# A change to a kernel

A Trainium2 kernel in Tile. Each change is traced through the code before it is run; then its result is given, and at the end why.

## The inputs

From the reference program:

~~~python
D_MODEL = 1024
BATCH = 1
SEQ = 256
DEPTH = 2
HEAD_DIM = 64
N_HEADS = D_MODEL // HEAD_DIM
MOBA_HEADS = N_HEADS // 2
DIL_HEADS = N_HEADS - MOBA_HEADS
MOBA_BLOCK = 256
MOBA_TOPK = 3
MOBA_QCHUNK = 16
DIL_PAIRS = ((128, 1), (512, 4), (2048, 16))
DIL_BLOCK = 128
NSA_HEADS = N_HEADS
NSA_GROUPS = 4
NSA_HPG = NSA_HEADS // NSA_GROUPS
NSA_CMP_LEN = 32
NSA_CMP_STRIDE = 16
NSA_CMP_HIDDEN = 2 * HEAD_DIM
NSA_SEL_BLOCK = 64
NSA_SEL_TOPN = 16
NSA_WINDOW = 512
NSA_WIN_BLOCK = 128
NSA_QCHUNK = 32
NSA_FORCE = 1.0e6
REL_BUCKETS = 32
REL_MAX_DIST = 2048
FFN_HIDDEN = -((-8 * D_MODEL) // (3 * 256)) * 256
PLE_DIM = 256
N_EVEN = (DEPTH + 1) // 2
N_ODD = DEPTH // 2
RMS_EPS = 1e-6
ATTN_SCALE = HEAD_DIM ** -0.5
F32 = jnp.float32
N_HEADS_2 = 8
N_KV_HEADS = 2
ATTN_WIDTH = N_HEADS_2 * HEAD_DIM
KV_WIDTH = N_KV_HEADS * HEAD_DIM
WINDOW = 128
BLOCK = 128
ROPE_DIM = HEAD_DIM // 4
ROPE_THETA = 500000.0
CONV_WIDTH = D_MODEL - ATTN_WIDTH
CONV_K = 3
N_EXPERT_GROUPS = 4
def setup_inputs(seed=0):
    out = dict(first_inputs(seed))
    for name, value in second_inputs(seed + 1).items():
        if name != "x":
            out[name + "_2"] = value
    return out
def setup_inputs(seed=0):
    import zlib
    import numpy as np
    out = dict(_drawn_inputs(seed))
    spreads = {}
    factors = {'norm_mix': 5.418,
     'norm_ffn': 2.821,
     'norm_ple': 8.0,
     'qn_moba': 8.0,
     'kn_moba': 8.0,
     'qn_dil': 8.0,
     'kn_dil': 8.0,
     'qn_nsa': 8.0,
     'kn_cmp': 8.0,
     'kn_slc': 8.0,
     'kn_win': 8.0,
     'cmp_k_pos': 7.999,
     'cmp_k_b1': 8.0,
     'cmp_k_b2': 8.0,
     'cmp_v_b1': 8.0,
     'cmp_v_b2': 5.48,
     'attn_sink_2': 8.0,
     'norm_attn_out_2': 4.325,
     'norm_conv_out_2': 4.967,
     'norm_ffn_2': 3.546,
     'b_router_group_2': 5.258,
     'b_router_expert_2': 4.737,
     'norm_final_2': 2.731}
    for name, (base, spread) in spreads.items():
        noise = np.random.default_rng([zlib.crc32(name.encode()), seed]).standard_normal(out[name].shape)
        drawn = base * np.exp(spread * noise) if base else spread * noise
        out[name] = jnp.asarray(drawn.astype(out[name].dtype))
    for name, factor in factors.items():
        out[name] = (out[name] * factor).astype(out[name].dtype)
    return out
~~~

## The kernel

This version passes the check below. Parts that the changes do not touch are left out, as marked.

~~~python
import math
from contextlib import ExitStack
import numpy as np
import concourse.bass as bass
import concourse.tile as tile
from concourse import mybir
from concourse._compat import with_exitstack
F32 = mybir.dt.float32
F32R = mybir.dt.float32r
BF16 = mybir.dt.bfloat16
I32 = mybir.dt.int32
AF = mybir.ActivationFunctionType
# ... lines 13 to 26 left out
def _constants():
    p = np.arange(128)
    t = np.arange(S).reshape(2, 128).T
# ... lines 30 to 60 left out
def _cols(a):
    return a.reshape(-1, 128).T
# ... lines 63 to 128 left out
class Split:
    def __init__(self, nc, ring, size):
        self.nc, self.ring, self.size = nc, ring, size
        self.jobs, self.at, self.made, self.free, self.low, self.pools = [], {}, {}, [], [], []
        self.second = nc.vector
# ... lines 134 to 140 left out
    def make(self, spare=0):
# ... lines 142 to 161 left out
        self.low.append((self.second, vl, src, vh, key if last else None))
# ... lines 163 to 181 left out
class Side:
    def __init__(self):
        self.jobs = []
    def later(self, n, fn):
        self.jobs.append([n, None, fn])
    def spawn(self, gen):
        self.step([0, gen, None])
    def step(self, job):
# ... lines 190 to 193 left out
        try:
            job[0] = next(gen)
# ... lines 196 to 198 left out
    def tick(self):
        now, self.jobs = self.jobs, []
        for job in now:
            job[0] -= 1
            if job[0] <= 0:
                self.step(job)
            else:
                self.jobs.append(job)
    def drain(self):
        while self.jobs:
            self.tick()
@with_exitstack
def tile_kernel(ctx: ExitStack, tc: tile.TileContext, x, out, cat, sat, stop=None):
# ... lines 212 to 229 left out
    side = Side()
# ... lines 231 to 266 left out
        def __init__(self, gain, to=None, low=None):
# ... lines 268 to 381 left out
    with ExitStack() as c1:
# ... lines 383 to 393 left out
        def plan_rows(name, w, nk, blocks=None):
            n1 = int(w.shape[1])
            for b in blocks or range((n1 + 511) // 512):
# ... lines 397 to 408 left out
                                  2 * q + 2 == kk)
        def plan_chunks(name, w, c2):
            ring.add((name, "t", c2), [(0, (2, 1024), w[256 * c2:256 * c2 + 256, :].rearrange("(k p) n -> p k n", p=128))])
            for s2 in range(2):
                split.add((name, 2 * c2 + s2), (name, "t", c2), lambda t, s2=s2: t[:, 1024 * s2:1024 * s2 + 1024], s2 == 1)
        def plan_rest(i):
            plan_rows(f"pp{i}", x["w_ple_proj"][i], 2)
            n = F // 128
            for j2 in range(n // 2):
                for nm in ("gate", "up"):
                    w = x["w_ffn_" + nm][i]
                    ring.add((nm, i, j2), [(0, (8, 256), w[:, 256 * j2:256 * j2 + 256].rearrange("(k p) n -> p k n", p=128))])
                ring.add(("d", i, j2), [(0, (2, 1024), x["w_ffn_down"][i][256 * j2:256 * j2 + 256, :].rearrange("(k p) n -> p k n", p=128))])
            def down(j):
                split.add(("d", i, j), ("d", i, j // 2), lambda t, s2=j % 2: t[:, 1024 * s2:1024 * s2 + 1024], j % 2 == 1)
            for j in range(n):
                for nm in ("gate", "up"):
                    split.add((nm, i, j), (nm, i, j // 2),
                              lambda t, s2=j % 2: t.rearrange("p (k n) -> p k n", k=8)[:, :, 128 * s2:128 * s2 + 128], j % 2 == 1)
                if 0 < j <= n - LATE:
                    down(j - 1)
            for j in range(n - LATE, n):
                down(j)
            plan_rows(f"pg{i}", x["w_ple_gate"][i], 8)
        plan_rows("ab", x["w_in_ab"][0], 8, [0, 1, 3, 4, 2, 5])
        for c2 in range(4):
            plan_chunks("oab", x["w_out_ab"][0], c2)
        plan_rest(0)
        plan_rows("nsa", x["w_in_nsa"][0], 8, [2])
        plan_rows("nsa", x["w_in_nsa"][0], 8, [3])
        for n in "kv":
            ring.add("w1" + n, [(0, (16, 128), x[f"cmp_{n}_w1"][0].rearrange("(j p) n -> p j n", p=128))])
        plan_rows("nsa", x["w_in_nsa"][0], 8, [0, 4])
        ring.add("gates", [(0, (8, 48), x["w_in_nsa"][0][:, 2560:2608].rearrange("(k p) n -> p k n", p=128))])
        split.add("gates", "gates", lambda t: t[:, :384].rearrange("p (k n) -> p k n", k=8), True)
        plan_rows("nsa", x["w_in_nsa"][0], 8, [1])
        for c2 in range(4):
            plan_chunks("onsa", x["w_out_nsa"][0], c2)
        plan_rest(1)
        for l in range(2):
            plan_hybrid(l)
            plan_moe(l)
        def proj(name, b, nq, pair=None, skew=None, mid=None, bank=acc, ahead=True):
            o = [bank(), bank()]
            xh, xl = pair or (XH, XL)
            def piece(q, t):
                vh, vl = split.get((name, b, q), ahead)
                for c in range(2):
                    k = 2 * q + c
                    mm3(o[t], xh[:, t, k], xl[:, t, k], vh[:, c, :], vl[:, c, :], k == 0, k == 2 * nq - 1)
            if skew:
                for t in range(2):
                    for q in range(nq):
                        if q == nq - 1 and t == 0:
                            skew()
                        if q == nq - 1 and t and mid:
                            mid()
                        piece(q, t)
                        if t:
                            split.done((name, b, q))
                        if q % 2:
                            side.tick()
                    yield t, o[t]
                return
            for q in range(nq):
                for t in range(2):
                    piece(q, t)
                split.done((name, b, q))
                side.tick()
            yield 0, o[0]
            yield 1, o[1]
        def proj2(*a, **k):
            return [o for _, o in proj(*a, **k)]
        def head_norm(o, nh, double=False, slow=False):
            ss = small.tile([128, 2, nh], F32, name="hss", tag=f"hss{nh}", bufs=2)
            for t in range(2):
                sq = ptile([128, 512], F32, "sq")
                nc.scalar.activation(sq[:, :64 * nh], o[t][:, :64 * nh], AF.Square)
                nc.vector.tensor_reduce(out=ss[:, t], in_=sq[:, :64 * nh].rearrange("p (h d) -> p h d", h=nh), axis=AX.X, op=ALU.add)
            if slow:
# ... lines 489 to 496 stand in the diff
                w = r[:, t * nh:t * nh + nh].unsqueeze(2).to_broadcast([128, nh, 64])
                if double:
                    for j in range(2):
                        nc.vector.tensor_mul(qn.rearrange("p (h j d) -> p h j d", h=nh, j=2)[:, :, j], v, w)
                else:
                    nc.vector.tensor_mul(qn[:, :64 * nh].rearrange("p (h d) -> p h d", h=nh), v, w)
                res.append(qn)
            return res
        def heads(o, nh, double, dst, scale, slow=False):
            qn = yield from head_norm(o, nh, double, slow)
            yield 0 if slow else 2
            n = int(dst.shape[1])
            for t in range(2):
                pt = wps()
                for c in range(n):
                    nc.tensor.transpose(pt[:, 128 * c:128 * c + 128], qn[t][:, 128 * c:128 * c + 128], ident)
                nc.scalar.activation(dst[:, :, 128 * t:128 * t + 128], pt[:, :128 * n].rearrange("p (c n) -> p c n", c=n), AF.Copy, scale=scale)
                if not (slow and t == 0):
                    yield 0
        def att_scores(sc, qT, kT, hp, kp):
            for lo, qs, n in ((0, slice(128, 256), 256), (256, slice(0, 128), 128)):
                for j in range(2):
                    r = slice(64 * j, 64 * j + 64)
                    nc.tensor.matmul(sc[j][:, lo:lo + n], qT[r, hp, qs], kT[r, kp, 0:n], start=True, stop=True)
        def att_bias(sc, T, hp):
            p = ptile([128, 2, 384], F32, "p", bufs=3)
            m = small.tile([128, 4], F32, name="m", tag="m")
            for j in range(2):
                nc.vector.tensor_tensor_reduce(out=p[:, j, 0:256], in0=sc[j][:, 0:256], in1=T[:, 2 * hp + j, :], scale=1.0,
                                               scalar=-3.0e38, op0=ALU.add, op1=ALU.max, accum_out=m[:, j:j + 1])
                nc.vector.tensor_tensor_reduce(out=p[:, j, 256:384], in0=sc[j][:, 256:384], in1=T[:, 2 * hp + j, 128:256], scale=1.0,
                                               scalar=-3.0e38, op0=ALU.add, op1=ALU.max, accum_out=m[:, 2 + j:3 + j])
            nm = small.tile([128, 4], F32, name="nm", tag="nm")
            nc.vector.tensor_scalar(nm, m, -1.0, None, ALU.mult)
            return p, nm
        def att_exp(p, nm):
            l = small.tile([128, 4], F32, name="l", tag="l")
            for j in range(2):
                nc.scalar.activation(p[:, j, 0:256], p[:, j, 0:256], AF.Exp, bias=nm[:, j:j + 1], accum_out=l[:, j:j + 1])
                nc.scalar.activation(p[:, j, 256:384], p[:, j, 256:384], AF.Exp, bias=nm[:, 2 + j:3 + j], accum_out=l[:, 2 + j:3 + j])
            return l
        def att_scale(p, l, gate):
            r = small.tile([128, 4], F32, name="r", tag="r")
            nc.vector.reciprocal(r, l)
            if gate is not None:
                nc.vector.tensor_mul(r, r, gate)
            for j in range(2):
                nc.vector.tensor_scalar(p[:, j, 0:256], p[:, j, 0:256], r[:, j:j + 1], None, ALU.mult)
                nc.vector.tensor_scalar(p[:, j, 256:384], p[:, j, 256:384], r[:, 2 + j:3 + j], None, ALU.mult)
        def att_transpose(pa, pb, p):
            for j in range(2):
                nc.tensor.transpose(pa[:, 256 * j:256 * j + 128], p[:, j, 256:384], ident)
                nc.tensor.transpose(pa[:, 256 * j + 128:256 * j + 256], p[:, j, 0:128], ident)
            for j in range(2):
                nc.tensor.transpose(pb[:, 128 * j:128 * j + 128], p[:, j, 128:256], ident)
        def att_take(pa, pb):
            ta = ptile([128, 2, 256], F32, "ta", tag="qn", bufs=4)
            tb = ptile([128, 2, 128], F32, "tb", bufs=3)
            nc.scalar.copy(ta, pa.rearrange("p (j n) -> p j n", j=2))
            nc.vector.tensor_copy(tb, pb[:, 0:256].rearrange("p (j n) -> p j n", j=2))
            return ta, tb
        def att_values(o, ta, tb, v, first, last):
            for j in range(2):
                nc.tensor.matmul(o[64 * j:64 * j + 64, :], v[0][j], ta[:, j, :], start=first, stop=False, skip_group_check=True)
            for j in range(2):
                nc.tensor.matmul(o[64 * j:64 * j + 64, 128:256], v[1][j], tb[:, j, :], start=False, stop=last, skip_group_check=True)
        def bias_tiles(rows):
            tiles = {}
            def get(q):
                for i in range(q, min(q + 2, len(rows))):
                    if i not in tiles:
                        tiles[i] = ptile([128, 4, 256], F32, "T")
                        src = bass.AP(tensor=rows_d.tensor, offset=rows_d.offset + rows[i] * 128 * 384 + 127, ap=[[383, 128], [128 * 384, 4], [1, 256]])
                        nc.gpsimd.dma_start(tiles[i], src)
                return tiles[q]
            return get
        class Attention:
            def __init__(self, units, T, end, mid, extra=None):
                self.units, self.T, self.end, self.mid, self.extra = units, T, end, mid, extra
                self.p, self.m, self.l, self.taken = {}, {}, {}, []
# ... lines 577 to 580 left out
            def scores(self, u):
                if u < len(self.units):
                    att_scores(self.sc, *self.units[u][:4])
            def bias(self, u):
                if u < len(self.units):
                    hp = self.units[u][2]
                    self.p[u], self.m[u] = att_bias(self.sc, self.T(hp // 2), hp % 2)
            def expo(self, u):
                if u < len(self.units):
                    self.l[u] = att_exp(self.p[u], self.m[u])
            def scale(self, u):
                if u < len(self.units):
                    att_scale(self.p[u], self.l[u], self.units[u][4])
            def values(self, u):
                if u < 0 or not self.units[u][7]:
                    return
                hp, o = self.units[u][2], self.pbo[:, 256:512]
                for i, (v, ta, tb) in enumerate(self.taken):
                    att_values(o, ta, tb, v, i == 0, i == len(self.taken) - 1 and not self.extra)
                self.taken = []
                if self.extra:
                    self.extra(hp, o)
                self.end(hp, o)
            def start(self):
                for u in range(2):
# ... lines 606 to 610 left out
                    yield 2
                self.scores(2)
            def run(self):
                n = len(self.units)
                for u in range(n):
# ... lines 616 to 623 left out
                    self.taken.append((self.units[u][5],) + att_take(self.pa, self.pbo))
                    side.tick()
                self.values(n - 1)
                held.clear()
        def att_out(c, o):
# ... lines 629 to 631 left out
        class OutProj:
            def __init__(self, name):
                self.name, self.o = name, None
            def chunk(self, c, ts=(0, 1), ahead=True):
                if self.o is None:
                    self.o = [[acc(), acc()] for _ in range(2)]
                vh, vl = split.get((self.name, c), ahead)
                for t in ts:
                    for b in range(2):
                        bs = slice(512 * b, 512 * b + 512)
                        mm3(self.o[t][b], XH[:, t, c], XL[:, t, c], vh[:, bs], vl[:, bs], c == 0, c == 7)
                if ts[-1] == 1:
                    split.done((self.name, c))
            def finish(self, nxt):
                for t in range(2):
                    self.chunk(7, (t,), False)
                add_tiles((0, 1), self.o, nxt)
        def ple_inputs(i, pp):
            pin = ptile([128, 2, 256], F32, "pin", bufs=1)
            nc.gpsimd.dma_start(pin, x["p"][i, 0].rearrange("(t p) d -> p t d", p=128))
            yield 2
            pp.extend(ptile([128, 2, 2, 128], F32R, "p" + n, bufs=1) for n in "hl")
            for t in range(2):
# ... lines 655 to 660 left out
                yield 0
# ... lines 662 to 665 left out
        def ffn(i, nm, nxt):
# ... lines 667 to 679 left out
            for j in range(n):
# ... lines 681 to 697 left out
                side.tick()
# ... lines 699 to 707 left out
        def ple(i, nm, pv, nxt):
            for b in range(2):
                split.second = nc.gpsimd if b else nc.vector
# ... lines 711 to 719 left out
            split.second = nc.vector
        rows_d = dram.tile([24, 128, 384], F32, name="rows_d")
        cbias = keep.tile([128, 2, 16, 16], F32, name="cbias")
        def bias_rows():
# ... lines 724 to 731 left out
            yield 3
# ... lines 733 to 739 left out
        def block_bias():
# ... lines 741 to 743 left out
            yield 0
# ... lines 745 to 750 left out
            yield 0
# ... lines 752 to 754 left out
        with Phase("mixer0"):
            ring.pump(2)
            side.spawn(bias_rows())
# ... lines 758 to 774 left out
            T = bias_tiles([0, 4, 16, 20])
            pp, pv = [], {}
            for n, (b, dst, mx, scale) in enumerate(((0, qT, 0, gq[:, 0:1]), (1, kT, 0, 1.0), (3, qT, 1, gq[:, 1:2]), (4, kT, 1, 1.0))):
                o = proj2("ab", b, 4, skew=None if n else lambda: nm.turn(1))
                side.spawn(heads(o, 8, False, dst[:, 4 * mx:4 * mx + 4], scale))
            T(0)
            outp = OutProj("oab")
            units = []
            for hp in range(8):
                vv = [[V[:, t, 128 * hp + 64 * j:128 * hp + 64 * j + 64] for j in range(2)] for t in range(2)]
                units.append((qT, kT, hp, hp, None, vv, True, True))
            att = Attention(units, T, att_out, lambda u: u > 1 and outp.chunk(u - 2, ahead=False))
            for mx in range(2):
                if mx:
                    side.drain()
                    att.hold()
                    side.spawn(att.start())
                    side.spawn(ple_inputs(0, pp))
# ... lines 793 to 795 left out
            side.drain()
            att.run()
            bb = block_bias()
            next(bb)
            nm = Norm(M["nf0"], XH, XL)
            outp.chunk(6)
            ple_product(0, 0, pp, pv)
            outp.finish(nm)
            ple_product(0, 1, pp, pv)
            nm.turn(0)
            next(bb)
# ... lines 807 to 823 left out
        def compress(n, src, at, use):
# ... lines 825 to 838 left out
            yield 1
# ... lines 840 to 857 left out
            yield 2
            po = wps()
            nc.tensor.matmul(po[:64, :64], w, M["w2" + n], start=True, stop=True)
            r = ptile([64, 64], F32, "cr", bufs=1)
            nc.vector.tensor_add(r, po[:64, :64], M["b2" + n][:64, :])
            yield from use(r)
        def nsa(nm, nxt):
            T = bias_tiles([0, 4, 8, 12])
            kc2 = ptile([128, 4, 32], F32, "kc2", bufs=1)
            vcz = ptile([128, 2, 8, 64], F32, "vcz", bufs=1)
            nc.gpsimd.memset(kc2, 0.0)
            def use_k(kc):
                junk = ptile([64, 64], F32, "cj", bufs=1)
                ss = small.tile([64, 1], F32, name="css", tag="css")
                nc.scalar.activation(junk, kc, AF.Square, accum_out=ss)
                r = rs(ss, 1.0 / 64, 1, 64)
                kd = ptile([64, 128], F32, "kd", bufs=1)
                for j in range(2):
                    nc.vector.tensor_scalar(kd[:, 64 * j:64 * j + 64], kc, r, None, ALU.mult)
                yield 1
                pt = wps()
                nc.tensor.transpose(pt[:, :64], kd, ident[:64, :64])
                for j in range(2):
                    r_ = slice(64 * j, 64 * j + 64)
                    nc.vector.tensor_scalar(kc2[r_, :, 16 * j:16 * j + 16], pt[r_, :64].rearrange("p (g c) -> p g c", g=4), M["kn_cmp"][r_], None, ALU.mult)
            def use_v(vc):
                yield 1
                pt = wps()
                for hh in range(2):
                    nc.tensor.matmul(pt[:, 64 * hh:64 * hh + 64], C["sel"][:64, 128 * hh:128 * hh + 128], vc, start=True, stop=True)
                for hh in range(2):
                    nc.vector.tensor_mul(vcz[:, hh], pt[:, 64 * hh:64 * hh + 64].unsqueeze(1).to_broadcast([128, 8, 64]),
                                         C["vmask"].unsqueeze(2).to_broadcast([128, 8, 64]))
            kvt = ptile([128, 2, 8, 128], F32, "kvt", tag="qT", bufs=1)
            o = proj2("nsa", 2, 4, skew=lambda: nm.turn(1))
            for t in range(2):
                ev = kvt[:, t].rearrange("p g (j d) -> p g j d", j=2)
                nc.scalar.copy(ev[:, :, 0], o[t].rearrange("p (g d) -> p g d", g=8))
                nc.vector.tensor_copy(ev[:, :, 1], ev[:, :, 0])
            kv = [kvt[:, t] for t in range(2)]
            side.later(1, lambda: side.spawn(compress("k", kv, 0, use_k)))
            side.later(3, lambda: side.spawn(compress("v", kv, 4, use_v)))
            def keys(o, name, gain):
                kT = ptile([128, 4, S], F32, name, bufs=1)
                return kT, heads(o, 4, True, kT, gain)
            def values(o, name):
                v = ptile([128, 2, 256], F32, name, bufs=1)
                for t in range(2):
                    nc.scalar.copy(v[:, t], o[t][:, 256:512])
                return v
            o3 = proj2("nsa", 3, 4)
            vs = values(o3, "vs")
            ksT, st = keys(o3, "ksT", M["kn_slc"])
            side.spawn(st)
            qT = ptile([128, 8, S], F32, "qT", bufs=1)
            gq = ptile([128, 1], F32, "gq", bufs=1)
            nc.vector.tensor_scalar(gq, M["qn_nsa"], 0.125, None, ALU.mult)
            o = proj2("nsa", 0, 4)
            side.spawn(heads(o, 8, False, qT[:, 0:4], gq))
            split.second = nc.gpsimd
            o = proj2("nsa", 4, 4)
            vw = values(o, "vw")
            kwT, st = keys(o, "kwT", M["kn_win"])
            side.spawn(st)
            ge = ptile([128, 2, 48], F32, "ge", bufs=1)
            gt = ptile([48, S], F32, "gt", tag="sq")
            gates = ptile([128, 3, 8, 4], F32, "gates", bufs=1)
            gc = ptile([128, 2, 16], F32, "gcm", bufs=1)
            def gate_steps(po):
                nc.vector.tensor_scalar(gt, po, -80.0, None, ALU.max)
                nc.scalar.activation(gt, gt, AF.Exp, scale=-1.0)
                nc.vector.tensor_scalar(gt, gt, 1.0, None, ALU.add)
                yield 1
                pt = wps()
                for t in range(2):
                    nc.tensor.transpose(pt[:, 48 * t:48 * t + 48], gt[:, 128 * t:128 * t + 128], ident[:48, :48])
                nc.vector.reciprocal(ge, pt[:, 0:96].rearrange("p (t n) -> p t n", t=2))
                for t in range(2):
                    for j in range(2):
                        nc.vector.tensor_copy(gates[:, :, :, 2 - 2 * t + j], ge[:, t].rearrange("p (hp j b) -> p j b hp", j=2, b=3)[:, j])
                    nc.vector.tensor_scalar(gc[:, t], ge[:, t].rearrange("p (h b) -> p b h", b=3)[:, 0], C["valid"][:, t:t + 1], None, ALU.mult)
            vh, vl = split.get("gates")
            po = acc()[:48, 0:256]
            for k in range(8):
                mm3(po, vh[:, k, :], vl[:, k, :], XH[:, :, k], XL[:, :, k], k == 0, k == 7)
            split.done("gates")
            side.spawn(gate_steps(po))
            T(0)
            ptc = ptile([128, 2, S], F32, "ptc", bufs=1)
            def blocks(hh):
                pt = wps()
                for t in range(2):
                    for i in range(4):
                        hp = 4 * hh + i
                        nc.tensor.matmul(pt[:, 128 * t + 32 * i:128 * t + 32 * i + 32], qT[:, hp, 128 * t:128 * t + 128], kc2[:, hp // 2, :], start=True, stop=True)
                pc = ptile([128, 2, 8, 16], F32, "pc", tag="sq")
                mx = small.tile([128, 2, 8], F32, name="cmx", tag="cmx", bufs=2)
                nc.vector.tensor_add(pc, pt[:, 0:256].rearrange("p (t h c) -> p t h c", t=2, c=16), cbias[:, :, 8 * hh:8 * hh + 8])
                nc.vector.tensor_reduce(out=mx, in_=pc, axis=AX.X, op=ALU.max)
                nc.vector.tensor_sub(pc, pc, mx.unsqueeze(3).to_broadcast([128, 2, 8, 16]))
                nc.scalar.activation(pc, pc, AF.Exp)
                yield 0
                nc.vector.tensor_reduce(out=mx, in_=pc, axis=AX.X, op=ALU.add)
                nc.vector.reciprocal(mx, mx)
                nc.vector.tensor_mul(mx, mx, gc[:, :, 8 * hh:8 * hh + 8])
                nc.vector.tensor_mul(pc, pc, mx.unsqueeze(3).to_broadcast([128, 2, 8, 16]))
                yield 0
                pt = wps()
                for t in range(2):
                    nc.tensor.transpose(pt[:, 128 * t:128 * t + 128], pc[:, t].rearrange("p h c -> p (h c)"), ident)
                nc.scalar.copy(ptc[:, hh], pt[:, 0:256])
            def extra(hp, o):
                for j in range(2):
                    nc.tensor.matmul(o[64 * j:64 * j + 64, :], vcz[:, hp // 4, (2 * hp + j) % 8, :], ptc[:, hp // 4, :],
                                     start=False, stop=True, skip_group_check=True)
            pp, pv = [], {}
            outp = OutProj("onsa")
            units = []
            for hp in range(8):
                g = hp // 2
# ... lines 978 to 984 stand in the diff
                yield 1
                yield from ple_inputs(1, pp)
            def late_queries():
                o = [acc(), acc()]
                for q in range(4):
                    vh, vl = split.get(("nsa", 1, q), q < 3)
                    for t in range(2):
                        for c in range(2):
                            k = 2 * q + c
# ... lines 994 to 1011 stand in the diff
            nxt.turn(0)
            nxt.turn(1)
            return pv
        first = ("mix0", "ffn0", "ple0")
        if stop not in first:
            with Phase("mixer1"):
                nxt = Norm(M["nf1"], XH, XL)
                pv = nsa(nm, nxt)
                nm = nxt
        if stop not in first + ("mix1",):
            nxt = Norm(M["m20"], XH, XL)
            qkv = rest(1, nm, nxt)
            nm = nxt
    RING2, RING3, SPLIT2, SPLIT3, MID = 5, 5, 6, 6, 0
    split2.spare = 0
    with ExitStack() as c2:
        const2 = c2.enter_context(tc.tile_pool(name="const2", bufs=1, reuse_waits="tile"))
        cst2 = const2.tile([128, int(x["cst2"].shape[1])], F32, name="cst2")
        sm2 = const2.tile([128, int(x["sm2"].shape[1])], F32, name="sm2")
        C.update((k, cst2[:, a:b]) for k, (a, b) in cat[1].items())
        M.update((k, sm2[:, a:b]) for k, (a, b) in sat[1].items())
        nc.gpsimd.dma_start(cst2, x["cst2"])
        nc.gpsimd.dma_start(sm2, x["sm2"])
        X = const2.tile([128, 2, 8, 128], F32, name="X")
        ring.room(c2.enter_context(tc.tile_pool(name="ring2", bufs=RING2, reuse_waits="tile")), RING2)
        ring.pump()
        def chunks(t, n):
            return t.rearrange("p (k n) -> p k n", k=n)
        def mixer(l, qkv, sq, yh, yl):
            qk = ptile([128, 2, 10, 64], F32, "qk", bufs=1)
            kd = ptile([128, 2, 2, 2, 64], F32, "kd", bufs=1)
            V = ptile([128, 2, 128], F32, "V", bufs=1)
            def take(t):
                q, kv = qkv[t]
                nc.scalar.copy(qk[:, t, 0:8], q.rearrange("p (h d) -> p h d", h=8))
                nc.vector.tensor_copy(qk[:, t, 8:10], kv[:, 0:128].rearrange("p (h d) -> p h d", h=2))
                nc.vector.tensor_copy(V[:, t], kv[:, 128:256])
                rt = ptile([128, 4, 10, 8], F32, "rt")
                cos = C["cos"][:, 8 * t:8 * t + 8].unsqueeze(1).to_broadcast([128, 10, 8])
                sin = C["sin"][:, 8 * t:8 * t + 8].unsqueeze(1).to_broadcast([128, 10, 8])
                x1, x2 = qk[:, t, :, 0:8], qk[:, t, :, 8:16]
                for i, (a, b) in enumerate(((x1, cos), (x2, sin), (x2, cos), (x1, sin))):
                    nc.vector.tensor_mul(rt[:, i], a, b)
                nc.vector.tensor_sub(x1, rt[:, 0], rt[:, 1])
                nc.vector.tensor_add(x2, rt[:, 2], rt[:, 3])
                for j in range(2):
                    nc.vector.tensor_copy(kd[:, t, :, j], qk[:, t, 8:10])
            for t in range(2):
                take(t)
            qT = ptile([128, 4, S], F32, "qT", bufs=1)
            kT = ptile([128, 2, S], F32, "kT", bufs=1)
            sink = M[f"sink{l}"]
            wm = C["wmask"].rearrange("p (t n) -> p t n", t=2)
            def parts(br, c, y, gain):
                if c == 0:
                    nc.scalar.activation(sq[:, br], y, AF.Square)
                else:
                    s_ = ptile([128, S], F32, "sqc")
                    nc.scalar.activation(s_, y, AF.Square)
                    nc.gpsimd.tensor_add(sq[:, br], sq[:, br], s_)
                g = gain[:, c:c + 1]
                nc.scalar.activation(yh[:, br, c], y, AF.Copy, scale=g)
                nc.vector.scalar_tensor_tensor(yl[:, br, c], y, g, yh[:, br, c], ALU.mult, ALU.subtract)
            def scores(hp):
                sc = [acc(), acc()]
                for t in range(2):
                    for j in range(2):
                        r = slice(64 * j, 64 * j + 64)
                        nc.tensor.matmul(sc[j][:, 256 * t:256 * t + 256], qT[r, hp, 128 * t:128 * t + 128], kT[r, hp // 2, :], start=True, stop=True)
                p = X.rearrange("p a k n -> p (a k n)").rearrange("p (u j t n) -> p u j t n", u=2, j=2, t=2)[:, hp % 2]
                m = small.tile([128, 2, 2], F32, name="m2", tag="m2")
                l_ = small.tile([128, 2, 2], F32, name="l2", tag="l2")
                e = small.tile([128, 2, 2], F32, name="e2", tag="e2")
                for j in range(2):
                    for t in range(2):
                        nc.vector.tensor_tensor_reduce(out=p[:, j, t], in0=sc[j][:, 256 * t:256 * t + 256], in1=wm[:, t], scale=1.0,
                                                       scalar=sink[:, 2 * hp + j:2 * hp + j + 1], op0=ALU.add, op1=ALU.max, accum_out=m[:, j, t:t + 1])
                nc.vector.tensor_scalar(m, m, -1.0, None, ALU.mult)
                nc.vector.tensor_add(e, m, sink[:, 2 * hp:2 * hp + 2].unsqueeze(2).to_broadcast([128, 2, 2]))
                for j in range(2):
# ... lines 1092 to 1117 left out
            def attention():
# ... lines 1119 to 1126 left out
                yield 0
                s = [scores(0)]
                yield 0
                s.append(scores(1))
                scale(*s[0])
                yield 0
                for hp in range(4):
# ... lines 1134 to 1136 left out
                    yield 0
                    values(hp, tk)
                    if hp < 2:
                        s.append(scores(hp + 2))
                        yield 0
            side.later(1, lambda: side.spawn(attention()))
            for c in range(4):
                pu, pb = wps(), wps()
                for nm, o in (("u", pu[:, 0:256]), ("c", pu[:, 256:512]), ("b", pb[:, 0:256])):
# ... lines 1146 to 1150 left out
                    side.tick()
# ... lines 1152 to 1161 left out
            side.drain()
# ... lines 1163 to 1514 left out
~~~

## The check

Each version is built for the chip and then run in the instruction-level simulator with its race detector on. The run must end, and the outputs must be finite and agree with the reference within bounds. A version can fail by a data race, a semaphore race, a deadlock, NaN or inf, wrong values, a read of memory that it has not written, or a refusal by the build. The simulator fills memory that was never written with NaN and refuses most reads of bytes that still belong to an earlier tile. Tile gives a tile its slot at its first write; tiles of one tag take their slots in the order in which the code first writes them, while other ready work may be reordered; a deadlock over slots is found when the kernel is built. The race detector takes semaphore waits and drains, with what follows from them, as order. Queue order serves between TensorE's matmuls and transposes, except in the row-tile case below; on another engine it does not order a compute instruction's write after an earlier compute instruction's read, whatever the distance. It also counts as data races, when nothing orders them, two engines on one PSUM bank and 32-partition quadrant, reads included; two matmuls from different row tiles of one tiling mode into one bank and quadrant; and two Pool instructions in which different Q7 cores both read or both write the same 16 partitions, the cores being counted from each operand's start partition. A wait on an engine's compute instruction covers its earlier compute instructions. Most reads of SBUF or PSUM bytes last written under another tensor's name are refused, padding included.

## Change 1, to the kernel above

~~~diff
--- before.py
+++ after.py
@@ -489,8 +489,6 @@
                 yield 0
             r = rs(ss.rearrange("p t h -> p (t h)"), 1.0 / 64, 2 * nh)
             res = []
-            if slow:
-                yield 0
             for t in range(2):
                 qn = ptile([128, 512], F32, "qn", bufs=4)
                 v = o[t][:, :64 * nh].rearrange("p (h d) -> p h d", h=nh)
@@ -978,7 +976,7 @@
                 for b, (kT, v) in enumerate(((ksT, vs), (kwT, vw))):
                     vv = [[v[:, t, 64 * g:64 * g + 64]] * 2 for t in range(2)]
                     units.append((qT, kT, hp, g, gates[:, 1 + b, hp, :], vv, b == 0, b == 1))
-            att = Attention(units, T, att_out, lambda u: outp.chunk(u // 2 - 2, (u % 2,), False) if u > 3 else u < 2 and next(fill), extra)
+            att = Attention(units, T, att_out, lambda u: outp.chunk((u - 3) // 2, ((u - 3) % 2,), False) if u > 2 else u < 2 and next(fill), extra)
             def second(o):
                 yield from heads(o, 8, False, qT[:, 4:8], gq, True)
                 yield from blocks(1)
@@ -994,18 +992,18 @@
                             mm3(o[t], XH[:, t, k], XL[:, t, k], vh[:, c, :], vl[:, c, :], k == 0, k == 7)
                     split.done(("nsa", 1, q))
                     if q == 3:
-                        side.spawn(second(o))
+                        side.later(1, lambda: side.spawn(second(o)))
                     yield
-            side.spawn(blocks(0))
+            side.later(2, lambda: side.spawn(blocks(0)))
             fill = late_queries()
-            side.drain()
             att.hold()
             for _ in att.start():
                 next(fill)
+                side.tick()
             split.second = nc.vector
             att.run()
             side.drain()
-            outp.chunk(6)
+            outp.chunk(6, (1,))
             ple_product(1, 0, pp, pv)
             outp.finish(nxt)
             ple_product(1, 1, pp, pv)
~~~

### Trace

1. The hunks, in order.
 - `head_norm`: one `yield 0` under `slow` goes, so `rs` and the two `qn` multiplies share a step.
 - `Attention(...)` lambda: output chunks start at u=3 with `(u - 3) // 2`, `(u - 3) % 2`. It touches the four `acc` banks of `OutProj` and XH/XL.
 - `late_queries`: `second(o)` is queued with `later(1, ...)`, not spawned at once.
 - `blocks(0)` is queued with `later(2, ...)`; `side.drain()` before `att.hold()` goes; one `side.tick()` is added per step of `att.start()`.
 - After `run`, `outp.chunk(6, (1,))`.

2. Does the shorter `head_norm` lose a write?
 - `second` formerly ran its squares in the mid call of u=1, `rs` at that trip's tick, the multiplies at tick u=2 and the transposes at tick u=3.
 - Now the squares run at tick u=1 (the `later`), `rs` and multiplies at tick u=2, and the transposes into `qT[:, 4:8]` at tick u=3.
 - The first reader of those columns is hp 4, unit 8. The write time is unchanged, so this closes.

3. Are the chunk indices complete?
 - u=3 gives chunk 0 t=0, u=4 chunk 0 t=1, u=9 chunk 3 t=0, u=15 chunk 6 t=0.
 - `chunk(6, (1,))` then finishes 6 and calls `split.done`; `finish` does 7 for both t.
 - Is XH of hp c ready? `self.values(n - 1)` after the loop suggests `values(u-1)` in trip u, so hp 0 (unit 1) ends in trip 2, before u=3; hp 6 (unit 13) ends in trip 14, before u=15. The body of `run` is left out, but mixer0's `chunk(u - 2)` keeps the same one-trip gap. The `acc` bank count is left out.

4. How many steps does `att.start()` yield?
 - `late_queries` yields four times, and its q=3 must run in the passing code; a fifth `next(fill)` would raise StopIteration.
 - The lambda supplies two (u=0, 1), so `start` yields two: one `yield 2` per trip of `for u in range(2)`, at the end of the trip.
 - Hence there is no tick before trip 0, one before trip 1, and two before `self.scores(2)`.

5. What did the removed `side.drain()` still have to finish?
 - `qT[:, 0:4]`: `heads` was spawned before `proj2("nsa", 4, 4)`, which ticks four times. Its `yield 2` and the t=0 and t=1 steps end within those. This one is done.
 - `ksT`: spawned before `proj2("nsa", 0, 4)`, so done as well.
 - `compress`: the visible yields need about seven ticks of the twelve after `later`, so done.
 - `kwT`: `side.spawn(st)` comes after the last `proj2`. `heads` with slow False runs through the norm and stops at `yield 0 if slow else 2`, leaving a count of 2. No `side.tick()` is printed between there and `att.start()`: the gates product calls only `split.get`, `mm3` and `split.done`.
 - `gate_steps`: count 1, waiting as well.

6. Who writes `kwT` before its first read?
 - The only write is `nc.scalar.activation(dst[:, :, 128 * t:128 * t + 128], ...)` in `heads`, after the yield of 2.
 - `tick` does `job[0] -= 1` and steps only when the count is `<= 0`. Tick 1 leaves 1; tick 2 writes columns 0:128; tick 3, inside `run`, writes 128:256.
 - Units alternate `ksT`, `kwT`; unit 1 has `kwT`, hp 0.
 - Trip u=1 of `start` must issue scores(1), since `self.scores(2)` follows the loop on the same `self.sc`. Lines 606 to 610 are left out, but scores(1) lies before the second yield, so after tick 1 only.
 - `att_scores` then reads `kT[r, kp, 0:n]` with n=256 and n=128: all of `kwT` for that head group, with no earlier write in the code. Tile orders accesses as they are traced, so a later write becomes a write after this read, not its producer. The tile `kwT` has no earlier write in this function. The suspicion holds.

7. The rest.
 - `blocks(0)`: the later fires at tick 2, after `gate_steps` at tick 1 wrote `gc`. Its three pieces run at tick 2, tick u=0 and tick u=1, so `ptc[:, 0]` is written before `extra` in trip 2. This closes.
 - `gates` is written at tick 1. Where scale(0) sits is left out.
 - scores(3) also reads `kwT`; its trip is left out.

8. Forecast: the first fault is the read of `kwT` by scores(1), traced before either column half is written. It is fixed by trace order and met on every schedule. A refusal by the builder of a tile read before its first write is the lesser alternative. Nothing else found ranks above it.

Verdict before the run: it reads memory that it has not written, or goes out of bounds (chance of passing: 10 in 100).

### Result

The version read memory that it had not written, or went out of bounds.

~~~text
RuntimeError: Attempt to read data for sbuf tensor kwT_4122 (id: 633) accessed memory that's potentially conflicting with
  - c2v_3807 (line 327, id: 579)
~~~

## Trying a fix

Step 6 found it: `kwT_4122` is the target of `keys(o, "kwT", ...)`, whose writes in `heads` are traced after the read by scores(1). The message's `c2v_3807` names an earlier tile whose bytes `kwT` takes over. Three ticks must pass between `side.spawn(st)` and `att.start()`; step 7's `gates` needs the same protection before scale(0).

~~~diff
--- before.py
+++ after.py
@@ -939,4 +939,6 @@
             for k in range(8):
                 mm3(po, vh[:, k, :], vl[:, k, :], XH[:, :, k], XL[:, :, k], k == 0, k == 7)
+                if k % 4 == 1:
+                    side.tick()
             split.done("gates")
             side.spawn(gate_steps(po))
@@ -995,4 +997,5 @@
                         side.later(1, lambda: side.spawn(second(o)))
                     yield
+            side.tick()
             side.later(2, lambda: side.spawn(blocks(0)))
             fill = late_queries()
~~~

The ticks at k=1 and k=5 bring the `kwT` count from 2 to 0 and write its first half; the third writes the second half and runs the last step of `gate_steps`. Both tiles are then complete before `att.start()`. `blocks(0)` is queued afterwards, so its timing stays. Remaining risks are the `acc` and `wps` bank counts and the left-out bodies of `start` and `run`, where the earlier output chunks might meet a slot deadlock or an unwritten XH chunk. Chance of passing: 77 in 100.

The patched version passed the check.

The pass bears out that tracing both writes of `kwT` before `att.start()` removes the refused read; the patched version was not run on a chip. "Three ticks must pass" before it is too strong: with two, the tick after the first yield of `att.start()` would write the second half before scores(1), if scores(1) stands in the second trip of its loop, whose lines are left out. For `kwT` alone the third tick is then not needed; it also places the last step of `gate_steps` before that start. That `gates` "needs the same protection" is a guess at left-out lines.

## Why change 1 failed

The deciding rule is the check's: most reads of bytes last written under another tensor's name are refused. Before the change, the removed `side.drain()` protected the read by running `heads` to its end ahead of the attention. The message does not name the reader; unit 1's score matmul is the likely one. A chip would be harmed too: the matmul would use stale bytes as keys, since no write precedes the read (not run).

The trace in hindsight. The forecast was right, by the right cause. Step 6 decided it, on step 5's finding that no printed tick follows the `kwT` spawn.

One sentence of step 2 is false, without effect: the first reader of `qT[:, 4:8]` is not unit 8 but `blocks(1)`, whose matmuls take hp 4 to 7 and which `second` enters after `heads`, at tick u=4. It follows the write in the same generator, so step 2's close stands.

Step 3's readiness of XH, step 6's place of scores(1) and step 5's "about seven ticks" for `compress` rested partly on left-out lines. The first result settles that the builder accepts the early read, so the lesser alternative of step 8 falls. The pass bears out the output chunks as the change places them. It does not settle where scale(0) stands, since the patched version writes `gates` before `att.start()`. No second fault showed.

To carry over. When a drain of deferred work is replaced by single ticks, count every pending generator's remaining ticks against the first reader of what it writes.
